# A change to a kernel

A Trainium2 kernel in Tile. Each change is traced through the code before it is run; then its result is given, and at the end why.

## The inputs

From the reference program:

~~~python
D_MODEL = 1024
BATCH = 1
SEQ = 1024
DEPTH = 1
MIX_WIDTH = D_MODEL
POOL_WIDTH = D_MODEL // 4
POOL_WINDOWS = (2, 4, 8, 16)
POOL_GROUP = POOL_WIDTH // len(POOL_WINDOWS)
HEAD_DIM = 64
ATTN_WIDTH = MIX_WIDTH - POOL_WIDTH
N_HEADS = ATTN_WIDTH // HEAD_DIM
DILATED_CONFIGS = ((128, 1), (512, 4), (2048, 16))
BLOCK = 128
ROPE_THETA = 10000.0
IN_WIDTH = POOL_WIDTH + 3 * ATTN_WIDTH
_FF_RAW = -(-8 * D_MODEL // 3)
D_FF = ((_FF_RAW + 255) // 256) * 256
EPS = 1e-6
kernel_name = "hybrid_pool_dilated_attn_block"
_drawn_inputs = setup_inputs
def setup_inputs(seed: int = 0) -> dict:
    key = jax.random.key(seed)
    ks = jax.random.split(key, 13)
    f32 = jnp.float32
    nrm = lambda k, shape, s: jax.random.normal(k, shape, f32) * s
    return {
        "x": jax.random.normal(ks[0], (BATCH, SEQ, D_MODEL), f32),
        "ln_pre_mix": 1.0 + nrm(ks[1], (DEPTH, D_MODEL), 0.05),
        "w_in": nrm(ks[2], (DEPTH, D_MODEL, IN_WIDTH), D_MODEL ** -0.5),
        "w_pool": nrm(ks[3], (DEPTH, len(POOL_WINDOWS), POOL_GROUP, POOL_GROUP), POOL_GROUP ** -0.5),
        "pool_scale": 1.0 + nrm(ks[4], (DEPTH, POOL_WIDTH), 0.1),
        "w_out": nrm(ks[5], (DEPTH, MIX_WIDTH, D_MODEL), MIX_WIDTH ** -0.5),
        "ln_post_mix": 1.0 + nrm(ks[6], (DEPTH, D_MODEL), 0.05),
        "ln_pre_ffn": 1.0 + nrm(ks[7], (DEPTH, D_MODEL), 0.05),
        "w_gate": nrm(ks[8], (DEPTH, D_MODEL, D_FF), D_MODEL ** -0.5),
        "w_up": nrm(ks[9], (DEPTH, D_MODEL, D_FF), D_MODEL ** -0.5),
        "w_down": nrm(ks[10], (DEPTH, D_FF, D_MODEL), D_FF ** -0.5),
        "ln_post_ffn": 1.0 + nrm(ks[11], (DEPTH, D_MODEL), 0.05),
    }
def setup_inputs(seed=0):
    import zlib
    import numpy as np
    out = dict(_drawn_inputs(seed))
    spreads = {}
    factors = {}
    for name, (base, spread) in spreads.items():
        noise = np.random.default_rng([zlib.crc32(name.encode()), seed]).standard_normal(out[name].shape)
        drawn = base * np.exp(spread * noise) if base else spread * noise
        out[name] = __import__('jax').numpy.asarray(drawn.astype(out[name].dtype))
    for name, factor in factors.items():
        out[name] = (out[name] * factor).astype(out[name].dtype)
    return out
~~~

## The kernel

This version passes the check below.

~~~python
from contextlib import ExitStack
import numpy as np
import concourse.bass as bass
import concourse.tile as tile
from concourse import mybir
from concourse._compat import with_exitstack
F32 = mybir.dt.float32
F32R = mybir.dt.float32r
AF = mybir.ActivationFunctionType
ALU = mybir.AluOpType
PSUM = bass.MemoryType.PSUM
DRAM = bass.MemoryType.DRAM
P = 128
T = 1024
D = 1024
NK = 8
NPAIR = 6
NF = 22
EPS = 1e-6
PPB = 8
PTB = 2
FWB = 5
S_END = 0.5
M_AT = 0.65
W_AT = 0.7
ON_DVE = ((0, 1),)
SWAP16 = [(i + 16) % 32 for i in range(32)]
def view(ap, offset, dims):
    return bass.AP(tensor=ap.tensor, offset=ap.offset + offset, ap=[list(ap.ap[0])] + [list(d) for d in dims])
@with_exitstack
def hybrid_block(ctx: ExitStack, tc: tile.TileContext, xT, w_in, w_pool, w_out, w_gate, w_up, w_down,
                 g1, g2, g3, g4, pscale, cost, sint, maskA, maskB, quadA, quadB, lsel, ident, perm, pinv, pinv0, out):
    nc = tc.nc
    mm = nc.tensor.matmul
    const = ctx.enter_context(tc.tile_pool(name="const", bufs=1))
    wpool = ctx.enter_context(tc.tile_pool(name="wpool", bufs=1))
    small = ctx.enter_context(tc.tile_pool(name="small", bufs=3))
    dram = ctx.enter_context(tc.tile_pool(name="dram", bufs=1, space=DRAM))
    psum = ctx.enter_context(tc.tile_pool(name="psum", bufs=2, space=PSUM))
    def bank(tag):
        return psum.tile([P, 512], F32, name="ps_" + tag, tag=tag)
    mixd = dram.tile([NK, P, T], F32, name="mixd")
    x1d = dram.tile([NK, P, T], F32, name="x1d")
    def cload(src, shape, name, pool=None):
        t = (pool or const).tile(shape, F32, name=name)
        nc.sync.dma_start(t, src)
        return t
    def raw_tile(src):
        r = wpool.tile([P, 1024], F32, name="wraw", tag="wraw", bufs=2)
        nc.sync.dma_start(r if len(src.ap) == 2 else r.rearrange("p (k m) -> p k m", k=NK), src)
        return r
    def split(dst, src, eng):
        nc.scalar.activation(dst[:, 0], src, AF.Copy)
        eng.tensor_tensor(dst[:, 1], src, dst[:, 0].bitcast(F32), ALU.subtract)
    def wtile(src, eng=None, pool=None, tag="whl", bufs=2):
        r = raw_tile(src)
        w = (pool or wpool).tile([P, 2, 1024], F32R, name=tag, tag=tag, bufs=bufs)
        split(w, r, eng or nc.gpsimd)
        return w
    PASSES = ((0, 0), (0, 1), (1, 0))
    half = const.tile([P, 1], F32, name="half")
    nc.vector.memset(half, -0.5)
    def rsqrt_mean(ssq, n, name):
        v = small.tile([P, n], F32, name=name + "v")
        nc.vector.tensor_scalar(v, ssq, 1.0 / D, EPS, op0=ALU.mult, op1=ALU.add)
        r = small.tile([P, n], F32, name=name + "r")
        nc.gpsimd.tensor_tensor(r, v, half.to_broadcast([P, n]), ALU.pow)
        return r
    xgp = ctx.enter_context(tc.tile_pool(name="xg", bufs=1, side="right"))
    right, left = ExitStack(), ExitStack()
    con1 = left.enter_context(tc.tile_pool(name="con1", bufs=1))
    att = left.enter_context(tc.tile_pool(name="att", bufs=2))
    qkp = right.enter_context(tc.tile_pool(name="qkp", bufs=1, side="right"))
    def slot(k, shape, dt, name):
        return xgp.tile(shape, dt, name=name, tag="xk%d" % k)
    g1s = cload(g1, [P, NK], "g1s", con1)
    g2s, g3s, g4s = (cload(g, [P, NK], "g%ds" % (n + 2)) for n, g in enumerate((g2, g3, g4)))
    idt = cload(ident, [P, P], "idt")
    ones = const.tile([P, 1], F32, name="ones")
    nc.vector.memset(ones, 1.0)
    xk = [slot(k, [P, 2, T], F32R, "x%d" % k) for k in range(NK)]
    sq = qkp.tile([P, T], F32, name="sq", tag="vT", bufs=1)
    w0 = []
    acc0 = {}
    for i, tag in enumerate(("s", "t")):
        for h in range(2):
            acc0[i, h] = bank(tag)
    def first(i, k):
        for a, b in PASSES:
            for h in range(2):
                mm(acc0[i, h], w0[i][:, a, k * P:(k + 1) * P], xk[k][:, b, h * 512:(h + 1) * 512],
                   start=(k == 0 and a + b == 0), stop=(k == NK - 1 and a == 1))
    def load_x(k):
        r = att.tile([P, T], F32, name="xraw", tag="pp", bufs=PPB)
        nc.sync.dma_start(r, xT[:, k])
        nc.scalar.activation(xk[k][:, 0], r, AF.Copy, scale=g1s[:, k:k + 1])
        nc.vector.scalar_tensor_tensor(xk[k][:, 1], r, g1s[:, k:k + 1], xk[k][:, 0].bitcast(F32),
                                       op0=ALU.mult, op1=ALU.subtract)
        return r
    def square(k, r):
        if k == 0:
            nc.scalar.activation(sq, r, AF.Square)
        else:
            nc.scalar.activation(r, r, AF.Square)
            nc.vector.tensor_tensor(sq, sq, r, ALU.add)
    xr0 = []
    for k in range(NK):
        xr0.append(load_x(k))
        if k < 2:
            w0.append(wtile(w_in[k], nc.gpsimd))
            for kk in range(k + 1):
                first(k, kk)
        if k < NK - 1:
            for i in range(min(k, 2)):
                first(i, k)
            square(k, xr0[k])
    square(NK - 1, xr0[NK - 1])
    cosr = cload(cost, [P, T], "cosr", con1)
    sinr = cload(sint, [P, T], "sinr", con1)
    mA = cload(maskA, [P, 256], "mA", con1)
    mB = cload(maskB, [P, 256], "mB", con1)
    qd = [cload(quadA, [P, 4], "qdA", con1), cload(quadB, [P, 4], "qdB", con1)]
    ls = [cload(lsel[i], [P, P], "ls%d" % i, con1) for i in range(2)]
    pmt = cload(perm, [P, P], "pmt", con1)
    sp = bank("o")
    for c in range(NK):
        mm(sp[:, c:c + 1], sq[:, c * P:(c + 1) * P], ones, start=True, stop=True)
        o = 512 * (c // 4)
        mm(sp[:, NK + c:NK + c + 1], sq[:, o + c % 4:o + 512:4], ones, start=True, stop=True)
    rstd = rsqrt_mean(sp[:, :2 * NK], 2 * NK, "n1")
    for i in range(2):
        first(i, NK - 1)
    def rstd_rows(rb):
        for h in range(2):
            pb = bank("o")
            for c in range(4):
                nc.tensor.transpose(pb[:, c * P:(c + 1) * P], rstd[:, 4 * h + c:4 * h + c + 1].to_broadcast([P, P]),
                                    idt)
            nc.scalar.activation(rb[:, h * 512:(h + 1) * 512], pb, AF.Copy)
    rb = att.tile([P, T], F32, name="rb", tag="pp", bufs=PPB)
    rstd_rows(rb)
    for h in range(2):
        sl = slice(h * 512, (h + 1) * 512)
        nc.vector.tensor_tensor(cosr[:, sl], cosr[:, sl], rb[:, sl], ALU.mult)
        nc.vector.tensor_tensor(sinr[:, sl], sinr[:, sl], rb[:, sl], ALU.mult)
    NAT = [[P, 4], [1, 32]]
    def rope(ps, h, dst, cls, eng=nc.gpsimd):
        sl = slice(h * 512, (h + 1) * 512)
        s = qkp.tile([P, 512], F32, name="rsw", tag="rsw", bufs=1)
        nc.vector.stream_shuffle(s, ps, SWAP16)
        c = qkp.tile([P, 512], F32, name="rco", tag="rco", bufs=1)
        nc.vector.tensor_tensor(c, ps, cosr[:, sl], ALU.mult)
        eng.tensor_tensor(s, s, sinr[:, sl], ALU.mult)
        eng.tensor_tensor(c, c, s, ALU.add)
        if cls:
            src = c.rearrange("p (j r) -> p r j", r=4)
            d = dst.rearrange("p a (r j) -> p a r j", r=4)[:, :, :, h * P:(h + 1) * P]
            for a in range(2):
                own, oth = slice(64 * a, 64 * a + 64), slice(64 - 64 * a, 128 - 64 * a)
                nc.scalar.activation(d[own, a], src[own], AF.Copy)
                nc.vector.tensor_tensor(d[oth, a], src[own], d[own, a].bitcast(F32), ALU.subtract)
        else:
            hi, lo = dst
            for a in range(2):
                own, oth = slice(64 * a, 64 * a + 64), slice(64 - 64 * a, 128 - 64 * a)
                nc.scalar.activation(hi[own, a], c[own], AF.Copy)
                nc.vector.tensor_copy(hi[oth, a], c[own])
                nc.vector.tensor_tensor(lo[own], c[own], hi[own, a].bitcast(F32), ALU.subtract)
    class Pair:
        pass
    def proj_half(mt, h, state, done):
        box = {}
        def step(k):
            if k == 0:
                if h == 0:
                    state["w%d" % mt] = wtile(w_in[mt], None, *((qkp, "k") if mt == 2 else ()))
                box["ps"] = bank("pj")
            w = state["w%d" % mt]
            for a, b in PASSES:
                mm(box["ps"], w[:, a, k * P:(k + 1) * P], xk[k][:, b, h * 512:(h + 1) * 512],
                   start=(k == 0 and a + b == 0), stop=(k == NK - 1 and a == 1))
            if k == NK - 1:
                done(box["ps"])
        return [lambda k=k: step(k) for k in range(NK)]
    def new_q(pr, h):
        pr.q[h] = (qkp.tile([P, 2, 512], F32R, name="qh", tag="qh", bufs=3),
                   qkp.tile([P, 512], F32R, name="ql", tag="ql", bufs=3))
        return pr.q[h]
    def q_half(pr, h):
        return proj_half(3 * pr.p, h, pr.st, lambda ps: rope(ps, h, new_q(pr, h), False))
    def k_half(pr, h):
        def done(ps):
            if h == 0:
                pr.k = qkp.tile([P, 2, T], F32R, name="k", tag="k", bufs=2)
            rope(ps, h, pr.k, True)
        return proj_half(3 * pr.p + 1, h, pr.st, done)
    def v_done(pr, h, ps):
        if h == 0:
            pr.vT = qkp.tile([P, T], F32, name="vT", tag="vT", bufs=1)
        sl = slice(h * 512, (h + 1) * 512)
        nc.scalar.activation(pr.vT[:, sl], ps, AF.Copy)
    def v_half(pr, h):
        return proj_half(3 * pr.p + 2, h, pr.st, lambda ps: v_done(pr, h, ps))
    def v_turn(pr):
        pr.v = {}
        def step(nat, h):
            if h == 0:
                pr.v[nat] = att.tile([P, 2, NK, P], F32R, name="v%d" % nat, tag="v%d" % nat, bufs=1)
            dst = pr.v[nat]
            t = bank("t")
            for j in range(4):
                src = (pr.vT[:, h * 512 + j:(h + 1) * 512:4] if nat
                       else pr.vT[:, h * 512 + j * P:h * 512 + (j + 1) * P])
                nc.tensor.transpose(t[:, j * P:(j + 1) * P], src, idt)
            for j in range(4):
                sc = rstd[:, NK * nat + 4 * h + j:NK * nat + 4 * h + j + 1]
                tj = t[:, j * P:(j + 1) * P]
                hi = dst[:, 0, 4 * h + j]
                nc.scalar.activation(hi, tj, AF.Copy, scale=sc)
                nc.vector.scalar_tensor_tensor(dst[:, 1, 4 * h + j], tj, sc, hi.bitcast(F32),
                                               op0=ALU.mult, op1=ALU.subtract)
        return [lambda n=n, h=h: step(n, h) for n, h in ((1, 0), (0, 0), (1, 1), (0, 1))]
    def narrow(side, h, j):
        return h == 0 and (side == 1 or j == 0)
    def scores(pr, h):
        un = pr.un[h] = Pair()
        un.sx = small.tile([P, 2, 2, 4, 2, 2], F32, name="sx", tag="sx")
        un.pp = {}
        def step(hd, side, jj):
            rows = slice(hd * 64, hd * 64 + 64)
            if jj == 0:
                un.pp[hd, side] = att.tile([P, 4, 256], F32, name="pp", tag="pp", bufs=PPB)
            pt = un.pp[hd, side]
            sx = un.sx
            q, kc = pr.q[h], pr.k
            s = bank("s")
            for j in (2 * jj, 2 * jj + 1):
                so = s[:, (j % 2) * 256:(j % 2) * 256 + 256]
                qb = 4 * h + j
                lo = 128 if narrow(side, h, j) else 0
                qs = slice(j * P, (j + 1) * P) if side == 0 else slice(j, 512, 4)
                for n, (lhs, kk) in enumerate(((q[0][:, hd, qs], kc[:, hd]), (q[1][rows, qs], kc[rows, hd]))):
                    rhs = (view(kk, 32 * max(qb - 1, 0), [[256, 4], [1, 64]]) if side == 0
                           else kk[:, j * 256:(j + 1) * 256])
                    mm(so, lhs, rhs, start=(n == 0), stop=(n == 1))
            for j in (2 * jj, 2 * jj + 1):
                so = s[:, (j % 2) * 256:(j % 2) * 256 + 256]
                lo = 128 if narrow(side, h, j) else 0
                if side == 0:
                    nb = 1 if lo else 2
                    so4 = so.rearrange("p (r b i) -> p r b i", r=4, b=2)[:, :, :nb]
                    mk4 = mA.rearrange("p (r b i) -> p r b i", r=4, b=2)[:, :, 2 - nb:]
                    po4 = pt[:, j, lo:].rearrange("p (b i r) -> p r b i", r=4, b=nb)
                    if lo:
                        so4, mk4, po4 = so4[:, :, 0], mk4[:, :, 0], po4[:, :, 0]
                else:
                    so4, mk4, po4 = so[:, :256 - lo], mB[:, lo:], pt[:, j, lo:]
                nc.vector.tensor_tensor_reduce(
                    po4, so4, mk4, op0=ALU.add, op1=ALU.min, scale=-0.125,
                    scalar=3e38, accum_out=sx[:, 0, side, j, hd, 0:1])
                nc.scalar.activation(pt[:, j, lo:], pt[:, j, lo:], AF.Exp,
                                     bias=sx[:, 0, side, j, hd, 0:1], scale=-1.0,
                                     accum_out=sx[:, 0, side, j, hd, 1:2])
        return [lambda a=a: step(*a) for a in [(hd, sd, jj) for hd in range(2) for sd in (1, 0) for jj in range(2)]]
    def merge(pr, h):
        un = pr.un[h]
        sx = un.sx
        ex = small.tile([P, 2, 4, 4, 4], F32, name="ex", tag="ex", bufs=2)
        own = sx[:, 0].rearrange("p s j a b -> p s j (a b)")
        e = bank("o")
        for sd in range(2):
            nc.vector.tensor_tensor(ex[:, sd], own[:, 1 - sd][:, None].to_broadcast([P, 4, 4, 4]),
                                    qd[1 - sd][:, :, None, None].to_broadcast([P, 4, 4, 4]), ALU.mult)
            mm(e[:, sd * 64:sd * 64 + 64], ls[sd], ex[:, sd].rearrange("p a b c -> p (a b c)"), start=True, stop=True)
        ev = e[:, :128].rearrange("p (s a b c) -> p s a c b", s=2, a=4, b=4)
        em = small.tile([P, 2, 4, 4, 4], F32, name="em", tag="em", bufs=2)
        for sd in range(2):
            nc.vector.tensor_tensor(em[:, sd], ev[:, sd], qd[sd][:, None, None, :].to_broadcast([P, 4, 4, 4]), ALU.mult)
        nc.vector.tensor_reduce(sx[:, 1].rearrange("p s j a b -> p (s j a b)"),
                                em.rearrange("p s a c b -> p (s a c) b"), op=ALU.add, axis=mybir.AxisListType.X)
        sv = sx.rearrange("p o s j a b -> p o (s j a) b")
        nm = small.tile([P, 16], F32, name="nm", tag="nm")
        nc.vector.tensor_tensor(nm, sv[:, 0, :, 0], sv[:, 1, :, 0], ALU.min)
        dd = small.tile([P, 2, 16], F32, name="dd", tag="dd")
        nc.vector.tensor_tensor(dd, nm[:, None].to_broadcast([P, 2, 16]), sv[:, :, :, 0], ALU.subtract)
        nc.scalar.activation(dd, dd, AF.Exp)
        de = small.tile([P, 2, 16], F32, name="de", tag="de")
        nc.vector.tensor_tensor(de, dd, sv[:, :, :, 1], ALU.mult)
        nc.vector.tensor_tensor(nm, de[:, 0], de[:, 1], ALU.add)
        nc.vector.reciprocal(nm, nm)
        wv = small.tile([P, 2, 4, 2], F32, name="wv", tag="wv")
        nc.vector.tensor_tensor(wv.rearrange("p s j a -> p (s j a)"), nm, dd[:, 0], ALU.mult)
        un.wv = wv
    def weigh(pr, h):
        un = pr.un[h]
        def step(hd, side, j):
            lo = 128 if narrow(side, h, j) else 0
            pv = un.pp[hd, side][:, j, lo:]
            if (hd, side) in ON_DVE:
                nc.vector.tensor_scalar(pv, pv, un.wv[:, side, j, hd:hd + 1], None, op0=ALU.mult)
            else:
                nc.gpsimd.tensor_scalar(pv, pv, un.wv[:, side, j, hd:hd + 1], 1.0, op0=ALU.mult, op1=ALU.mult)
        return [lambda a=(hd, side, j): step(*a) for hd in range(2) for side in (1, 0) for j in range(4)]
    GROUPS = ([[(1, r, r, 1) for r in range(4)],
               [(0, 0, 0, 1), (0, 0, 1, 0), (0, 1, 1, 1), (0, 1, 2, 0)],
               [(0, 2, 2, 1), (0, 2, 3, 0), (0, 3, 3, 1)]],
              [[(1, r, r, 0) for r in range(4)],
               [(1, 4 + r, r, 1) for r in range(4)],
               [(0, 4, 0, 1), (0, 4, 1, 0), (0, 5, 1, 1), (0, 5, 2, 0)],
               [(0, 6, 2, 1), (0, 6, 3, 0), (0, 7, 3, 1), (0, 3, 0, 0)]])
    def values(pr, h):
        un = pr.un[h]
        groups = GROUPS[h]
        turned, o = {}, {}
        def turn(hd, gi):
            g = groups[gi]
            t = bank("t")
            for n, (side, kb, qs, part) in enumerate(g):
                nc.tensor.transpose(t[:, n * P:(n + 1) * P], un.pp[hd, side][:, qs, part * P:part * P + P],
                                    idt if side else pmt)
            w = len(g) * P
            ptr = turned[hd, gi] = att.tile([P, 2, 512], F32R, name="ptr", tag="ptr", bufs=PTB)
            nc.scalar.activation(ptr[:, 0, :w], t[:, :w], AF.Copy)
            nc.vector.tensor_tensor(ptr[:, 1, :w], t[:, :w], ptr[:, 0, :w].bitcast(F32), ALU.subtract)
        def product(hd, gi):
            g = groups[gi]
            if gi == 0:
                o[hd] = bank("o")
                if hd == 0:
                    un.mix = att.tile([P, 512], F32, name="mix", tag="mix")
            ptr = turned[hd, gi]
            n = 0
            while n < len(g):
                side, kb, qs, part = g[n]
                two = side == 0 and n + 1 < len(g) and g[n + 1][1] == kb
                wd = 2 * P if two else P
                if side == 1:
                    oo = o[hd][0:64, qs * P:(qs + 1) * P]
                else:
                    oo = view(o[hd][0:64], 32 * qs, ([[32, 2]] if two else []) + NAT)
                last = gi == len(groups) - 1 and n + wd // P == len(g)
                for i, (a, b) in enumerate(PASSES):
                    mm(oo, pr.v[side][:, a, kb, hd * 64:hd * 64 + 64], ptr[:, b, n * P:n * P + wd],
                       start=(gi == 0 and n == 0 and i == 0), stop=(last and i == 2), skip_group_check=True)
                n += wd // P
            if gi == len(groups) - 1:
                mix = un.mix[64 * hd:64 * hd + 64].rearrange("p (j r) -> p r j", r=4)
                res = o[hd][0:64].rearrange("p (r j) -> p r j", r=4)
                if hd == 0:
                    nc.scalar.activation(mix, res, AF.Copy)
                else:
                    nc.vector.tensor_copy(mix, res)
                    nc.sync.dma_start(mixd[2 + pr.p, :, h * 512:(h + 1) * 512], un.mix)
        ids = [(hd, gi) for hd in range(2) for gi in range(len(groups))]
        return [lambda a=a: turn(*a) for a in ids], [lambda a=a: product(*a) for a in ids]
    pool = Pair()
    pool.st = {}
    def pool_half(i, h):
        def done(ps):
            if i + h == 0:
                pool.u = qkp.tile([P, 2, T], F32, name="u", tag="k", bufs=2)
            nc.scalar.activation(pool.u[:, i, h * 512:(h + 1) * 512], ps, AF.Copy)
        return proj_half(18 + i, h, pool.st, done)
    def pool_means():
        rb, s20 = (lambda t: (t[:, 0], t[:, 1]))(slot(0, [P, 2, T], F32, "rbs"))
        rstd_rows(rb)
        b = [slot(1 + i, [P, 2, T], F32, "pb%d" % i) for i in range(2)]
        s21 = slot(3, [P, 2, T], F32, "s21")[:, 0]
        for i in range(2):
            pool_mean(i, pool.u[:, i], rb, b[i][:, 0], b[i][:, 1], (s20, s21)[i], nc.vector if i else nc.gpsimd)
    def pool_mean(i, u, rb, b0, b1, s2, eng):
        def shift(o, a, s):
            eng.tensor_tensor(o[:, s:], a[:, s:], a[:, :T - s], ALU.add)
            eng.tensor_copy(o[:, :s], a[:, :s])
        nc.vector.tensor_tensor(u, u, rb, ALU.mult)
        shift(b0, u, 1)
        shift(b1, b0, 2)
        if i == 1:
            shift(b0, b1, 4)
            shift(b1, b0, 8)
        for (lo, hi), b in (((0, 64), b0), ((64, 128), b1)):
            t0 = small.tile([P, 16], F32, name="pt0", tag="pt0")
            nc.vector.tensor_tensor(t0[lo:hi], b[lo:hi, :16], pi0[lo:hi, i], ALU.mult)
            nc.vector.tensor_tensor(s2[lo:hi, :16], t0[lo:hi], u[lo:hi, :16], ALU.subtract)
            nc.vector.scalar_tensor_tensor(s2[lo:hi, 16:], b[lo:hi, 16:], pi[lo:hi, i:i + 1], u[lo:hi, 16:],
                                           op0=ALU.mult, op1=ALU.subtract)
        dhl = slot(1 + i, [P, 2, T], F32R, "dhl")
        split(dhl, s2, eng)
        wr = att.tile([P, P], F32, name="wpr", tag="mix")
        nc.sync.dma_start(wr, w_pool[i])
        wp = att.tile([P, 2, P], F32R, name="wp", tag="mix")
        split(wp, wr, nc.vector)
        for h in range(2):
            ps = bank("pj")
            for n, (a, b) in enumerate(PASSES):
                mm(ps, wp[:, a], dhl[:, b, h * 512:(h + 1) * 512], start=(n == 0), stop=(n == 2))
            mix = att.tile([P, 512], F32, name="mixp", tag="mix")
            nc.scalar.activation(mix, ps, AF.Copy, scale=psc[:, i:i + 1])
            nc.sync.dma_start(mixd[i, :, h * 512:(h + 1) * 512], mix)
    psc = cload(pscale, [P, 2], "psc", con1)
    pi = cload(pinv, [P, 2], "pi", con1)
    pi0 = cload(pinv0, [P, 2, 16], "pi0", con1)
    def emit(*lists):
        todo = []
        for n, (steps, lo, hi) in enumerate(lists):
            for i, s in enumerate(steps):
                todo.append((lo + (hi - lo) * i / max(len(steps), 1), n, i, s))
        todo.sort(key=lambda x: x[:3])
        for x in todo:
            x[3]()
    pairs = []
    for p in range(NPAIR):
        pr = Pair()
        pr.p, pr.q, pr.un, pr.st = p, {}, {}, {}
        pairs.append(pr)
    q0 = [new_q(pairs[0], h) for h in range(2)]
    rope(acc0[0, 0], 0, q0[0], False)
    pairs[0].k = qkp.tile([P, 2, T], F32R, name="k", tag="k", bufs=2)
    rope(acc0[1, 0], 0, pairs[0].k, True, nc.vector)
    rope(acc0[1, 1], 1, pairs[0].k, True)
    rope(acc0[0, 1], 1, q0[1], False)
    def fill(p, slot):
        nx = pairs[p + 1] if p + 1 < NPAIR else None
        if slot == 0:
            f = v_half(pairs[p], 0) + v_half(pairs[p], 1) if p == 0 else v_half(pairs[p], 1)
            if nx:
                return f + q_half(nx, 0) + q_half(nx, 1)
            return f + [s for i in range(2) for h in range(2) for s in pool_half(i, h)]
        if nx and p == 0:
            return k_half(nx, 0) + k_half(nx, 1) + v_half(nx, 0)
        if nx:
            return k_half(nx, 0) + k_half(nx, 1) + v_half(nx, 0)
        return [pool_means]
    prev = None
    for p in range(NPAIR):
        pr = pairs[p]
        for h in range(2):
            lists = []
            if h == 1:
                for f in v_turn(pr):
                    f()
            lists.append((scores(pr, h), 0.0, S_END))
            if prev:
                ts, vs = values(*prev)
                n = len(ts)
                lists += [(ts, 0.0, 1.0 - 1.5 / n), (vs, 1.5 / n, 1.0)]
                lists.append((weigh(*prev)[8:], -0.1, 0.4))
            lists.append((fill(p, h), 0.02, 1.0))
            lists.append(([lambda h=h: merge(pr, h)], M_AT, M_AT))
            lists.append(([lambda h=h: [f() for f in weigh(pr, h)[:8]]], W_AT, W_AT))
            emit(*lists)
            prev = (pr, h)
    KS = ((2, 3), (4, 5), (0, 1), (6, 7))
    def mixed(h, new):
        m = {}
        for n, ks in enumerate(KS):
            r = wpool.tile([P, 2, 512], F32, name="wraw", tag="wraw", bufs=2)
            t = new(n)
            for i, k in enumerate(ks):
                m[k] = t[:, i]
            for sl in ((slice(0, 1), slice(1, 2)) if n == 3 else (slice(0, 2),)):
                nc.sync.dma_start(r[:, sl], mixd[ks[0] + sl.start:ks[0] + sl.stop, :, h * 512:(h + 1) * 512]
                                  .rearrange("k p t -> p k t"))
                nc.scalar.activation(t[:, sl, 0], r[:, sl], AF.Copy)
                nc.vector.tensor_tensor(t[:, sl, 1], r[:, sl], t[:, sl, 0].bitcast(F32), ALU.subtract)
        return m
    def out_proj(h, m, z, done):
        box = {}
        def step(d, ks):
            if ks[0] == KS[0][0]:
                box["w"] = wtile(w_out[d])
                box["ps"] = bank("s" if d % 2 else "pj")
            w = box["w"]
            for k in ks:
                for a, b in PASSES:
                    mm(box["ps"], w[:, a, k * P:(k + 1) * P], m[k][:, b],
                       start=(k == KS[0][0] and a + b == 0), stop=(k == KS[3][1] and a == 1))
            if ks[0] == KS[3][0]:
                nc.scalar.activation(z(d), box["ps"], AF.Copy)
                if done:
                    done(d, box["ps"])
        return [lambda a=(d, ks): step(*a) for d in range(NK) for ks in KS]
    def zrows(h):
        zs = [slot(2 * h + i, [P, 4, 512], F32, "z%d%d" % (h, i)) for i in range(2)]
        return lambda d: zs[d // 4][:, d % 4]
    m0 = mixed(0, lambda n: slot(4 + n, [P, 2, 2, 512], F32R, "m0%d" % n))
    z0 = zrows(0)
    ts, vs = values(*prev)
    n = len(ts)
    emit((weigh(*prev)[8:], -0.1, 0.4), (ts, 0.0, 1.0 - 1.5 / n), (vs, 1.5 / n, 1.0),
         (out_proj(0, m0, z0, None), 0.1, 1.0))
    right.close()
    left.close()
    mid = ctx.enter_context(tc.tile_pool(name="mid", bufs=1, side="right"))
    ffnl = ctx.enter_context(tc.tile_pool(name="ffnl", bufs=1))
    h2 = (ffnl.tile([P, NK, T], F32R, name="h2h"), ffnl.tile([P, NK, T], F32R, name="h2l"))
    def strip(name, bufs):
        return ffnl.tile([P, 512], F32, name=name, tag=name, bufs=bufs)
    class Squares:
        def __init__(self):
            self.sq = strip("sq", 1)
        def add(self, d, src):
            if d == 0:
                nc.scalar.activation(self.sq, src, AF.Square)
            else:
                jk = strip("p", 3)
                nc.scalar.activation(jk, src, AF.Square)
                nc.vector.tensor_tensor(self.sq, self.sq, jk, ALU.add)
        def rows(self):
            sp = bank("o")
            for c in range(4):
                mm(sp[:, c:c + 1], self.sq[:, c * P:(c + 1) * P], ones, start=True, stop=True)
            r = rsqrt_mean(sp[:, :4], 4, "nr")
            pb = bank("o")
            for c in range(4):
                nc.tensor.transpose(pb[:, c * P:(c + 1) * P], r[:, c:c + 1].to_broadcast([P, P]), idt)
            rb = strip("rb", 1)
            nc.scalar.activation(rb, pb, AF.Copy)
            return rb
    def residual(h, z, sq):
        sl = slice(h * 512, (h + 1) * 512)
        rb = sq.rows()
        s3 = Squares()
        for d in range(NK):
            if d % 2 == 0:
                xr = wpool.tile([P, 2, 512], F32, name="wraw", tag="wraw", bufs=2)
                nc.sync.dma_start(xr, xT[:, d:d + 2, sl])
            zd = z(d)
            nc.vector.scalar_tensor_tensor(zd, zd, g2s[:, d:d + 1], rb, op0=ALU.mult, op1=ALU.mult)
            nc.gpsimd.tensor_tensor(zd, zd, xr[:, d % 2], ALU.add)
            nc.sync.dma_start(x1d[d, :, sl], zd)
            s3.add(d, zd)
        rb = s3.rows()
        for d in range(NK):
            p = strip("p", 3)
            nc.vector.scalar_tensor_tensor(p, z(d), g3s[:, d:d + 1], rb, op0=ALU.mult, op1=ALU.mult)
            nc.scalar.activation(h2[0][:, d, sl], p, AF.Copy)
            (nc.gpsimd if d % 2 else nc.vector).tensor_tensor(h2[1][:, d, sl], p, h2[0][:, d, sl].bitcast(F32),
                                                              ALU.subtract)
    sq0 = Squares()
    for d in range(NK):
        sq0.add(d, z0(d))
    residual(0, z0, sq0)
    m1 = mixed(1, lambda n: mid.tile([P, 2, 2, 512], F32R, name="fw", tag="fw", bufs=FWB))
    z1 = zrows(1)
    sq1 = Squares()
    emit((out_proj(1, m1, z1, sq1.add), 0.0, 1.0))
    residual(1, z1, sq1)
    ys = [slot(k, [P, 2, T], F32, "y%d" % k) for k in range(4)]
    y = [ys[d // 2][:, d % 2] for d in range(NK)]
    ffs = {}
    def ftile(src):
        return wtile(src, None, mid, "fw", FWB)
    def gate_up(f, hs=(0, 1)):
        wg = ftile(w_gate[f])
        wu = ftile(w_up[f])
        if f not in ffs:
            ffs[f] = slot(4 + f % 4, [P, 2, T], F32R, "ff%d" % f)
        ff = ffs[f]
        for h in hs:
            pg, pu = bank("pj"), bank("s")
            for ps, w in ((pg, wg), (pu, wu)):
                for k in range(NK):
                    for a, b in PASSES:
                        mm(ps, w[:, a, k * P:(k + 1) * P], h2[b][:, k, h * 512:(h + 1) * 512],
                           start=(k == 0 and a + b == 0), stop=(k == NK - 1 and a == 1))
            sg = strip("p", 3)
            nc.scalar.activation(sg, pg, AF.Silu)
            nc.vector.tensor_tensor(sg, sg, pu, ALU.mult)
            sl = slice(h * 512, (h + 1) * 512)
            nc.scalar.activation(ff[:, 0, sl], sg, AF.Copy)
            nc.vector.tensor_tensor(ff[:, 1, sl], sg, ff[:, 0, sl].bitcast(F32), ALU.subtract)
    def down(g, last):
        ws = [wtile(w_down[2 * g + i]) for i in range(2)]
        fs = [ffs[2 * g + i] for i in range(2)]
        for h in range(2):
            sl = slice(h * 512, (h + 1) * 512)
            if last:
                sq = Squares()
            for d in range(NK):
                ps = bank("o" if d % 2 else "t")
                n = 0
                for i in range(2):
                    for a, b in PASSES:
                        mm(ps, ws[i][:, a, d * P:(d + 1) * P], fs[i][:, b, sl], start=(n == 0), stop=(n == 5))
                        n += 1
                if g == 0:
                    nc.scalar.activation(y[d][:, sl], ps, AF.Copy)
                else:
                    nc.vector.tensor_tensor(y[d][:, sl], y[d][:, sl], ps, ALU.add)
                if last:
                    sq.add(d, y[d][:, sl])
            if last:
                finish(h, sq)
    def finish(h, sq):
        sl = slice(h * 512, (h + 1) * 512)
        xs = []
        for n in range(2):
            xs.append(mid.tile([P, 4, 512], F32, name="fw", tag="fw", bufs=FWB))
            nc.sync.dma_start(xs[n], x1d[4 * n:4 * n + 4, :, sl].rearrange("k p t -> p k t"))
        rb = sq.rows()
        for d in range(NK):
            yd = y[d][:, sl]
            nc.vector.scalar_tensor_tensor(yd, yd, g4s[:, d:d + 1], rb, op0=ALU.mult, op1=ALU.mult)
            (nc.vector if h and d % 3 == 0 else nc.gpsimd).tensor_tensor(yd, yd, xs[d // 4][:, d % 4], ALU.add)
            nc.sync.dma_start(out[d * P:(d + 1) * P, sl], yd)
    EARLY = 3
    for h in range(2):
        for f in range(EARLY):
            gate_up(f, (h,))
    down(0, False)
    for f in range(EARLY, NF):
        gate_up(f)
        if f % 2 == 0:
            down(f // 2 - 1, False)
    down(NF // 2 - 1, True)
def _rope_rows():
    d = np.concatenate([np.arange(0, 16), np.arange(32, 48), np.arange(16, 32), np.arange(48, 64)])
    return d
def _consts():
    freqs = (10000.0 ** (-np.arange(32) * (2.0 / 64))).astype(np.float32)
    ang = (np.arange(T, dtype=np.float32)[None, :] * freqs[:, None]).astype(np.float32)
    cos = np.cos(ang.astype(np.float64))
    sin = np.sin(ang.astype(np.float64))
    d = np.tile(_rope_rows(), 2)
    f = d % 32
    cost = cos[f].astype(np.float32)
    sint = (np.where(d < 32, -1.0, 1.0)[:, None] * sin[f]).astype(np.float32)
    p = np.arange(128)
    nat = p
    dist = np.concatenate([128 + nat[:, None] - nat[None, :], nat[:, None] - nat[None, :]], axis=1)
    neg = -3e38
    dist = dist.reshape(128, 2, 32, 4).transpose(0, 3, 1, 2).reshape(128, 256)
    maskA = np.where((dist >= 0) & (dist <= 128), 0.0, neg).astype(np.float32)
    ds = np.concatenate([128 + p[:, None] - p[None, :], p[:, None] - p[None, :]], axis=1)
    cnt = np.where(ds >= 0, (ds <= 128).astype(int) + (ds % 4 == 0), 0)
    maskB = np.where(cnt == 0, neg, np.where(cnt == 2, 8.0 * np.log(2.0), 0.0)).astype(np.float32)
    four = np.arange(4)[None, :]
    quadA = (p[:, None] % 4 == four).astype(np.float32)
    quadB = (p[:, None] // 32 == four).astype(np.float32)
    toA = (p[:, None] % 32 == p[None, :] // 4).astype(np.float32)
    lsel = np.stack([toA, toA.T])
    ident = np.eye(128, dtype=np.float32)
    perm = (32 * (p[:, None] % 4) + p[:, None] // 4 == p[None, :]).astype(np.float32)
    win = np.array([[2, 4], [8, 16]])
    wp = np.stack([win[i][p // 64] for i in range(2)], axis=1)
    pinv = (1.0 / wp).astype(np.float32)
    pinv0 = (1.0 / np.minimum(np.arange(16)[None, None] + 1, wp[:, :, None])).astype(np.float32)
    return dict(cost=cost, sint=sint, maskA=maskA, maskB=maskB, quadA=quadA, quadB=quadB, lsel=lsel, ident=ident,
                perm=perm, pinv=pinv, pinv0=pinv0)
def _arrange(i):
    x = np.asarray(i["x"])[0]
    w_in = np.asarray(i["w_in"])[0]
    a = {}
    a["xT"] = x.T.reshape(NK, P, T).transpose(1, 0, 2)
    rr = _rope_rows()
    cols = []
    for p in range(NPAIR):
        qk = np.concatenate([p * 128 + rr, p * 128 + 64 + rr])
        cols += [256 + qk, 1024 + qk, 1792 + p * 128 + np.arange(128)]
    cols += [np.arange(128), np.arange(128, 256)]
    wi = w_in[:, np.concatenate(cols)]
    def mtiles(w):
        return w.reshape(NK, P, -1, P).transpose(2, 1, 0, 3)
    a["w_in"] = mtiles(wi)
    wp = np.asarray(i["w_pool"])[0]
    bd = np.zeros((2, P, P), wp.dtype)
    for g in range(4):
        o = 64 * (g % 2)
        bd[g // 2, o:o + 64, o:o + 64] = wp[g]
    a["w_pool"] = bd
    a["w_out"] = mtiles(np.asarray(i["w_out"])[0])
    a["w_gate"] = mtiles(np.asarray(i["w_gate"])[0])
    a["w_up"] = mtiles(np.asarray(i["w_up"])[0])
    a["w_down"] = np.asarray(i["w_down"])[0].reshape(NF, P, D)
    a["g1"] = np.asarray(i["ln_pre_mix"])[0].reshape(NK, P).T
    a["g2"] = np.asarray(i["ln_post_mix"])[0].reshape(NK, P).T
    a["g3"] = np.asarray(i["ln_pre_ffn"])[0].reshape(NK, P).T
    a["g4"] = np.asarray(i["ln_post_ffn"])[0].reshape(NK, P).T
    a["pscale"] = np.asarray(i["pool_scale"])[0].reshape(2, P).T
    a.update(_consts())
    return a
_ARGS = ["xT", "w_in", "w_pool", "w_out", "w_gate", "w_up", "w_down", "g1", "g2", "g3", "g4", "pscale",
         "cost", "sint", "maskA", "maskB", "quadA", "quadB", "lsel", "ident",
         "perm", "pinv", "pinv0"]
def kernel(**inputs):
    import concourse.bacc as _bacc
    from concourse.bass_utils import run_bass_kernel_spmd as _run
    nc = _bacc.Bacc("TRN2", target_bir_lowering=False, num_devices=1)
    arrs = _arrange(inputs)
    arrays, args = {}, []
    for name in _ARGS:
        a = np.ascontiguousarray(arrs[name])
        arrays["in_%s_dram" % name] = a
        args.append(nc.dram_tensor("in_%s_dram" % name, a.shape, mybir.dt.from_np(a.dtype), kind="ExternalInput").ap())
    o = nc.dram_tensor("out_0_dram", (D, T), F32, kind="ExternalOutput").ap()
    with tile.TileContext(nc, schedule_with_timeline_sim=True) as tc:
        hybrid_block(tc, *args, o)
    r = _run(nc, [arrays], core_ids=[0])
    return np.ascontiguousarray(np.asarray(r.results[0]["out_0_dram"]).T).reshape(1, T, D)
~~~

## The check

Each version is built for the chip and then run in the instruction-level simulator with its race detector on. The run must end, and the outputs must be finite and agree with the reference within bounds. A version can fail by a data race, a semaphore race, a deadlock, NaN or inf, wrong values, a read of memory that it has not written, or a refusal by the build. The simulator fills memory that was never written with NaN and refuses most reads of bytes that still belong to an earlier tile. Tile gives a tile its slot at its first write; tiles of one tag take their slots in the order in which the code first writes them, while other ready work may be reordered; a deadlock over slots is found when the kernel is built. The race detector takes semaphore waits and drains, with what follows from them, as order. Queue order serves between TensorE's matmuls and transposes, except in the row-tile case below; on another engine it does not order a compute instruction's write after an earlier compute instruction's read, whatever the distance. It also counts as data races, when nothing orders them, two engines on one PSUM bank and 32-partition quadrant, reads included; two matmuls from different row tiles of one tiling mode into one bank and quadrant; and two Pool instructions in which different Q7 cores both read or both write the same 16 partitions, the cores being counted from each operand's start partition. A wait on an engine's compute instruction covers its earlier compute instructions. Most reads of SBUF or PSUM bytes last written under another tensor's name are refused, padding included.

## Change 1, to the kernel above

~~~diff
--- before.py
+++ after.py
@@ -20,6 +20,7 @@
 PPB = 8
 PTB = 2
 FWB = 5
+EARLY = 3
 S_END = 0.5
 M_AT = 0.65
 W_AT = 0.7
@@ -497,13 +498,12 @@
     def strip(name, bufs):
         return ffnl.tile([P, 512], F32, name=name, tag=name, bufs=bufs)
     class Squares:
-        def __init__(self):
-            self.sq = strip("sq", 1)
         def add(self, d, src):
             if d == 0:
+                self.sq = strip("sq", 2)
                 nc.scalar.activation(self.sq, src, AF.Square)
             else:
-                jk = strip("p", 3)
+                jk = strip("p", 2)
                 nc.scalar.activation(jk, src, AF.Square)
                 nc.vector.tensor_tensor(self.sq, self.sq, jk, ALU.add)
         def rows(self):
@@ -519,57 +519,65 @@
             return rb
     def residual(h, z, sq):
         sl = slice(h * 512, (h + 1) * 512)
-        rb = sq.rows()
         s3 = Squares()
-        for d in range(NK):
-            if d % 2 == 0:
-                xr = wpool.tile([P, 2, 512], F32, name="wraw", tag="wraw", bufs=2)
-                nc.sync.dma_start(xr, xT[:, d:d + 2, sl])
-            zd = z(d)
-            nc.vector.scalar_tensor_tensor(zd, zd, g2s[:, d:d + 1], rb, op0=ALU.mult, op1=ALU.mult)
-            nc.gpsimd.tensor_tensor(zd, zd, xr[:, d % 2], ALU.add)
-            nc.sync.dma_start(x1d[d, :, sl], zd)
-            s3.add(d, zd)
-        rb = s3.rows()
-        for d in range(NK):
-            p = strip("p", 3)
-            nc.vector.scalar_tensor_tensor(p, z(d), g3s[:, d:d + 1], rb, op0=ALU.mult, op1=ALU.mult)
+        box = {}
+        def first_rows():
+            box["r"] = sq.rows()
+        def add(i):
+            xr = wpool.tile([P, 2, 512], F32, name="wraw", tag="wraw", bufs=2)
+            nc.sync.dma_start(xr, xT[:, 2 * i:2 * i + 2, sl])
+            for d in (2 * i, 2 * i + 1):
+                zd = z(d)
+                nc.vector.scalar_tensor_tensor(zd, zd, g2s[:, d:d + 1], box["r"], op0=ALU.mult, op1=ALU.mult)
+                nc.gpsimd.tensor_tensor(zd, zd, xr[:, d % 2], ALU.add)
+                nc.sync.dma_start(x1d[d, :, sl], zd)
+                s3.add(d, zd)
+        def second_rows():
+            box["r"] = s3.rows()
+        def scale(d):
+            p = strip("p", 2)
+            nc.vector.scalar_tensor_tensor(p, z(d), g3s[:, d:d + 1], box["r"], op0=ALU.mult, op1=ALU.mult)
             nc.scalar.activation(h2[0][:, d, sl], p, AF.Copy)
             (nc.gpsimd if d % 2 else nc.vector).tensor_tensor(h2[1][:, d, sl], p, h2[0][:, d, sl].bitcast(F32),
                                                               ALU.subtract)
+        return ([first_rows] + [lambda i=i: add(i) for i in range(4)],
+                [second_rows] + [lambda d=d: scale(d) for d in range(NK)])
+    m1 = mixed(1, lambda n: mid.tile([P, 2, 2, 512], F32R, name="fw", tag="fw", bufs=FWB))
     sq0 = Squares()
-    for d in range(NK):
-        sq0.add(d, z0(d))
-    residual(0, z0, sq0)
-    m1 = mixed(1, lambda n: mid.tile([P, 2, 2, 512], F32R, name="fw", tag="fw", bufs=FWB))
     z1 = zrows(1)
     sq1 = Squares()
-    emit((out_proj(1, m1, z1, sq1.add), 0.0, 1.0))
-    residual(1, z1, sq1)
+    ra, rs = residual(0, z0, sq0)
+    emit((out_proj(1, m1, z1, sq1.add), 0.0, 1.0), ([lambda d=d: sq0.add(d, z0(d)) for d in range(NK)], 0.0, 0.1),
+         (ra, 0.15, 0.4), (rs, 0.5, 0.9))
+    ra1, rs1 = residual(1, z1, sq1)
     ys = [slot(k, [P, 2, T], F32, "y%d" % k) for k in range(4)]
     y = [ys[d // 2][:, d % 2] for d in range(NK)]
     ffs = {}
     def ftile(src):
         return wtile(src, None, mid, "fw", FWB)
     def gate_up(f, hs=(0, 1)):
-        wg = ftile(w_gate[f])
-        wu = ftile(w_up[f])
-        if f not in ffs:
-            ffs[f] = slot(4 + f % 4, [P, 2, T], F32R, "ff%d" % f)
-        ff = ffs[f]
-        for h in hs:
-            pg, pu = bank("pj"), bank("s")
-            for ps, w in ((pg, wg), (pu, wu)):
-                for k in range(NK):
-                    for a, b in PASSES:
-                        mm(ps, w[:, a, k * P:(k + 1) * P], h2[b][:, k, h * 512:(h + 1) * 512],
-                           start=(k == 0 and a + b == 0), stop=(k == NK - 1 and a == 1))
-            sg = strip("p", 3)
-            nc.scalar.activation(sg, pg, AF.Silu)
-            nc.vector.tensor_tensor(sg, sg, pu, ALU.mult)
+        box = {}
+        def products(h, i):
+            if h == hs[0] and i == 0:
+                box["w"] = ftile(w_gate[f]), ftile(w_up[f])
+                if f not in ffs:
+                    ffs[f] = slot(4 + f % 4, [P, 2, T], F32R, "ff%d" % f)
+            ps = box[h, i] = bank("s" if i else "pj")
+            w = box["w"][i]
+            for k in range(NK):
+                for a, b in PASSES:
+                    mm(ps, w[:, a, k * P:(k + 1) * P], h2[b][:, k, h * 512:(h + 1) * 512],
+                       start=(k == 0 and a + b == 0), stop=(k == NK - 1 and a == 1))
+            if i == 0:
+                return
+            ff = ffs[f]
+            sg = strip("p", 2)
+            nc.scalar.activation(sg, box[h, 0], AF.Silu)
+            nc.vector.tensor_tensor(sg, sg, ps, ALU.mult)
             sl = slice(h * 512, (h + 1) * 512)
             nc.scalar.activation(ff[:, 0, sl], sg, AF.Copy)
             nc.vector.tensor_tensor(ff[:, 1, sl], sg, ff[:, 0, sl].bitcast(F32), ALU.subtract)
+        return [lambda a=(h, i): products(*a) for h in hs for i in range(2)]
     def down(g, last):
         ws = [wtile(w_down[2 * g + i]) for i in range(2)]
         fs = [ffs[2 * g + i] for i in range(2)]
@@ -604,13 +612,12 @@
             nc.vector.scalar_tensor_tensor(yd, yd, g4s[:, d:d + 1], rb, op0=ALU.mult, op1=ALU.mult)
             (nc.vector if h and d % 3 == 0 else nc.gpsimd).tensor_tensor(yd, yd, xs[d // 4][:, d % 4], ALU.add)
             nc.sync.dma_start(out[d * P:(d + 1) * P, sl], yd)
-    EARLY = 3
-    for h in range(2):
-        for f in range(EARLY):
-            gate_up(f, (h,))
+    emit(([x for f in range(EARLY) for x in gate_up(f, (0,))], 0.0, 1.0), (ra1, 0.05, 0.4), (rs1, 0.5, 0.9))
+    for f in range(EARLY):
+        emit((gate_up(f, (1,)), 0, 1))
     down(0, False)
     for f in range(EARLY, NF):
-        gate_up(f)
+        emit((gate_up(f), 0, 1))
         if f % 2 == 0:
             down(f // 2 - 1, False)
     down(NF // 2 - 1, True)
~~~

### Trace

1. Hunks in the diff's order:
 - `EARLY = 3` moves to module level.
 - `Squares` loses `__init__`. Its accumulator becomes `strip("sq", 2)`, made in `add` at `d == 0`. `jk` becomes `strip("p", 2)`.
 - `residual` returns two step lists, `[first_rows, add x4]` and `[second_rows, scale x8]`. These touch tags `sq`, `p`, `rb`, `wraw`, PSUM tag `o`, and tensors `x1d` and `h2`.
 - `m1 = mixed(1, ...)` moves ahead of the half-0 residual. It touches tags `fw` and `wraw`.
 - `out_proj(1)` is emitted together with the sq0 adds, `ra` and `rs`.
 - The `ys` tiles (tags `xk0..xk3`) are now requested before `ra1` and `rs1` run.
 - `gate_up` returns steps. Its banks are `pj` and `s`, and its tags are `fw`, `wraw`, `p` and `xk4..7`.
 - The tail emits the half-0 gates with `ra1` and `rs1`, then the half-1 gates, then the rest.

2. Space. A strip is 512 x 4 = 2048 bytes. Before: sq 1 + p 3 + rb 1 = 5 strips. After: sq 2 + p 2 + rb 1 = 5 strips. Every remaining `strip("p", ...)` call says 2: `jk`, `scale` and `sg`. No other tile shape changes, so `ffnl` and `mid` keep their sizes. PSUM still has tags s, t, o and pj with two buffers each, which is 8 banks. This closes.

3. Order in the first `emit`. `out_proj(1)` has 32 steps at i/32.
 - The sq0 adds sit at 0, 0.0125, ..., 0.0875.
 - `ra` has 5 steps: 0.15, 0.20, 0.25, 0.30, 0.35.
 - `rs` has 9 steps: 0.50, 0.544, ..., 0.856.
 - `first_rows` at 0.15 comes after the last sq0 add at 0.0875, so the sum is complete.
 - `second_rows` at 0.50 comes after `add(3)` at 0.35.
 - `zd` is first overwritten at 0.20, after every `sq0.add(d, z0(d))` has read it.

 Data order matches the old program.

4. Tag `sq`, two slots. Does a third live sum appear?
 - sq0 is first written at 0.
 - sq1 is first written at out_proj step 3 (d = 0, ks = (6,7)), position 0.094.
 - s3 of half 0 is first written in `add(0)` at 0.20. The oldest tenant, sq0, has its last read in `sq.rows()` at 0.15, so its slot comes free from earlier code.
 - sq1's last add is step 31. It is read by `ra1`'s `first_rows`.
 - s3 of half 1 is first written at 0.12 of the second emit. The half-0 s3 was last read at 0.50 of the first emit.
 - The final `down` makes one per half, and each is read by `finish`.

 With the old single slot, sq1 at 0.094 would have waited on sq0, whose reader stands later. The second buffer removes that wait.

5. Could `self.sq` be read before it exists? `sq0.add(0)` precedes 0.15. `s3.add(0, zd)` runs in `add(0)` before `second_rows`. `sq1.add` with d = 0 precedes the second emit. In `down`, `sq.add(d, ...)` starts at 0. Each `d == 0` activation writes the whole [128, 512] strip, so no unwritten byte is read.

6. Tag `rb`, one slot. Tenants are:
 - sq0 rows at 0.15, last read in `add(3)` at 0.35;
 - s3 rows at 0.50, last read in `scale(7)` at 0.856;
 - `ra1` rows at 0.05 of the second emit, last read at 0.33;
 - `rs1` rows at 0.50, last read at 0.856;
 - then the two rows of `finish`.

 Lifetimes are disjoint in code order. `box["r"]` is replaced only in `first_rows` and `second_rows`, and the out_proj `box` is a separate dictionary.

7. Tag `p`, two slots. `jk` lives for one square and one add. The tile in `scale` lives for one step. `sg` is taken only after both products are issued and ends within the step. Each reader stands in the same step as the allocation, so two slots cannot make a tile wait on later code.

8. Tag `wraw`, two slots, now shared by interleaved streams. At out_proj step 4d a raw tile is loaded and immediately split. In `add(i)`, `xr` is loaded and both reads (d = 2i, 2i+1) are in that step. For example, `add(0)` at 0.20 lies between step 6 (0.1875) and step 7 (0.219). The weight raw tile of step 8 comes after it and waits only for earlier tenants. `xr`'s release needs `rb`, which needs the ones matmuls and transposes at 0.15, all earlier. Every slot wait and data wait points backward in code, so no cycle forms. Tag `whl` has only out_proj's weights in this emit: the weight of d is last used at step 4d+3, before step 4d+4.

9. `mixed(1)` earlier. It reads `mixd[..., 512:1024]`. Pool rows 0 and 1 come from `pool_means`. Rows 2 to 7 are filled for half 1 by `values`, the last being row 7 in the emit before `right.close()`. All writers precede the call. The four `fw` tiles fit in five. `sl` for n = 3 is split in two, and both parts are written. `m1` is held through step 31 of the first emit. In the second emit `ftile(w_gate[0])` takes the fifth slot and `ftile(w_up[0])` takes a slot whose m1 readers are already in code. The `fw` pool is opened at the same place, after the closes.

10. `ys` requested before `rs1` reads `z1`. Does y2 steal `xk2` while z10 is in use? A slot is given at first write. y is first written in `down(0)`, `nc.scalar.activation(y[d][:, sl], ps, AF.Copy)`, after both emits. z10 and z11 were first written in out_proj(1) and are last read by `rs1`'s scale. z00 and z01 are last read at 0.856 of the first emit. First-write order in xk0..3 is z then y, so the bytes are not shared while z is in use.

11. `gate_up` by steps. For f = 0, hs = (0,): `products(0, 0)` loads both weights, makes ff0 and fills `pj`. `products(0, 1)` fills `s`, then Silu reads `box[h, 0]`. Later, hs = (1,): `h == hs[0]` is true with h = 1, so a new `box["w"]` is loaded and `ffs` is kept. For f = 3 with hs = (0,1), weights load once at h = 0 and serve four steps. `f` is a call parameter, so the lambdas do not share a late value. ff0..ff2 take xk4..6, whose m0 tiles ended with out_proj(0). ff4 reuses xk4 after `down(0)` read ff0.

12. `h2` regions. The half-0 gates read `h2[b][:, k, 0:512]`, written by `rs` in the previous emit, whose steps all ran. `rs1` writes columns 512:1024 during these gates, which is disjoint. The half-1 gates are emitted after `rs1`. `down(0)` reads ff0 and ff1 in both halves, after both gate groups.

13. PSUM. While out_proj holds `pj` or `s`, `rows()` uses only `o`: sp, then pb. The Trainium skill's PSUM page says a starting matmul clears bits over its own bank and the quadrants it writes, so an open group in `pj` or `s` keeps its bits when sp's `start=True` writes the other bank. In the second emit `pj` is held from `products(h, 0)` to `products(h, 1)`, and the interleaved `ra1` and `rs1` never take `pj`. Slot reuse and bank access waits are inserted by the framework from tracked accesses.

14. Engine legality. The Pool ops written out in `residual` are still SBUF only: the zd add with `xr` and the h2 low part with `p`. The ScalarE square of `box["ps"]` and the DVE product with `pu` (now `ps`) have one PSUM operand, as before. `emit` with integer bounds 0 and 1 divides to floats, and the sort key excludes the callable.

15. Weighing. No step left an open fault. The riskiest new accesses are the `sq` accumulator of sq1 living beside sq0 and s3, closed by `strip("sq", 2)` with sq0's last read at 0.15 before s3's first write at 0.20, and `z1` read after `ys` is requested, closed by the slot being given at y's first write in `down(0)`. The arithmetic is unchanged, so the forecast is a pass.

Verdict before the run: it passes the check (chance of passing: 91 in 100).

### Result

The version passed the check.

## Why change 1 passed

A near version deadlocked:

~~~text
DeadlockException: Deadlock detected!
Tile sq_5213 (needed by I-5313, InstActivation from kernel.py::505) is waiting for a slot of tag 'sq' (without tag= or offset=, a tile's tag is its name) of pool 'ffnl' (bufs=1); all of that tag's slots are held by sq_5212.
Tile p_5367 (needed by I-5368, InstActivation from kernel.py::508) is waiting for a slot of tag 'p' (without tag= or offset=, a tile's tag is its name) of pool 'ffnl' (bufs=3); all of that tag's slots are held by p_5317, p_5347, p_5353.
Tile ps_pj_5549 (needed by I-5550, InstMatmult from kernel.py::477) is waiting for a slot of tag 'pj' of pool 'psum' (bufs=2); all of that tag's slots are held by ps_pj_5335, ps_pj_5445.
[cut]
~~~

From that version to this one:

~~~diff
--- before.py
+++ after.py
@@ -499,11 +499,10 @@
         return ffnl.tile([P, 512], F32, name=name, tag=name, bufs=bufs)
     class Squares:
-        def __init__(self):
-            self.sq = strip("sq", 1)
         def add(self, d, src):
             if d == 0:
+                self.sq = strip("sq", 2)
                 nc.scalar.activation(self.sq, src, AF.Square)
             else:
-                jk = strip("p", 3)
+                jk = strip("p", 2)
                 nc.scalar.activation(jk, src, AF.Square)
                 nc.vector.tensor_tensor(self.sq, self.sq, jk, ALU.add)
@@ -537,5 +536,5 @@
             box["r"] = s3.rows()
         def scale(d):
-            p = strip("p", 3)
+            p = strip("p", 2)
             nc.vector.scalar_tensor_tensor(p, z(d), g3s[:, d:d + 1], box["r"], op0=ALU.mult, op1=ALU.mult)
             nc.scalar.activation(h2[0][:, d, sl], p, AF.Copy)
@@ -573,5 +572,5 @@
                 return
             ff = ffs[f]
-            sg = strip("p", 3)
+            sg = strip("p", 2)
             nc.scalar.activation(sg, box[h, 0], AF.Silu)
             nc.vector.tensor_tensor(sg, sg, ps, ALU.mult)
~~~

The change could most easily have broken on the `sq` tag. `sq1` is first written at out_proj step 3 (0.094) and last read by `ra1`'s `first_rows` in the next `emit`. Half 0's `s3` is first written at 0.20, inside that lifetime. `self.sq = strip("sq", 2)` keeps this sound: sq0's last read is at 0.15, so `s3` takes its slot.

The near version had `strip("sq", 1)`. Its message says sq_5213 waits while sq_5212 holds the only slot. Likely these are `s3` and `sq1`: `Squares()` in `residual` directly follows `sq1 = Squares()`, whereas the `zrows(1)` tiles stand between sq0 and sq1.

`s3` could not start, so its `jk` tiles stayed held by adds that could not run. The message shows all three `p` slots held and p_5367 waiting. Likely `sq1.add` then stalled too and its banks stayed held, as the `pj` wait shows, so `out_proj` could not finish and `sq1` never freed.

The deciding rule comes from the code and the message: a one-slot tag cannot serve two overlapping sums when the first one's last read cannot be reached until the second has started. The old order was sequential, finishing each sum before the next began. Moving `strip` into `add` likely does not matter, since the slot is given at first write; that move alone was not run.

On a chip. No chip run of this version is shown, and a pass in the simulator leaves that open.

The trace in hindsight. Step 4 decided it: "The oldest tenant, sq0, has its last read in `sq.rows()` at 0.15" gives `s3` its slot at 0.20. For the single slot, step 4 names only sq1 waiting on sq0, a wait that the reader at 0.15 can end. The lethal wait is likely `s3` on `sq1`, whose reader is in the next `emit`, and the trace does not name it. Recounted positions agree: 0.094, 0.15, 0.20, 0.856, and 5 strips before and after. The pass settles for the build that two `p` slots suffice once `s3` can start, and that the early `ys` request does no harm.

To carry over. When sequential phases are interleaved, count for each tag the tiles live at once, from first write to last read across both `emit` calls, and compare that count with `bufs`; a blocked accumulator also holds its scratch tiles.
